# A change to a kernel

A Trainium2 kernel in raw Bass. Each change is traced through the code before it is run; then its result is given, and at the end why.

## The inputs

From the reference program:

~~~python
D_MODEL = 1024
BATCH = 1
SEQ = 256
DEPTH = 1
MLA_HEADS = 8
MLA_NOPE = 64
MLA_ROPE = 32
MLA_V = 64
MLA_QK = MLA_NOPE + MLA_ROPE
MLA_Q_RANK = 256
MLA_KV_RANK = 128
RET_HEADS = 4
RET_DK = 64
RET_DV = 128
CHUNK = 128
Q_BLOCK = 128
D_FF = 4 * D_MODEL
ROPE_BASE = 10000.0
EPS = 1e-5
MLA_WIDTH = MLA_HEADS * MLA_V
RET_WIDTH = RET_HEADS * RET_DV
MIX_WIDTH = MLA_WIDTH + RET_WIDTH
ALPHA = (2.0 * DEPTH) ** 0.25
BETA = (8.0 * DEPTH) ** -0.25
IN_SPLITS = (MLA_Q_RANK, MLA_KV_RANK, MLA_ROPE,
             RET_HEADS * RET_DK, RET_HEADS * RET_DK, RET_WIDTH, RET_WIDTH)
IN_WIDTH = sum(IN_SPLITS)
IN_OFFSETS = tuple(int(v) for v in np.cumsum(IN_SPLITS)[:-1])
N_META = 16
DN_HEADS = 4
DN_HEAD_DIM = 128
DN_WIDTH = DN_HEADS * DN_HEAD_DIM
DN_CONV = 4
DN_CHUNK = 64
SB_HEADS = 8
SB_HEAD_DIM = 64
SB_WIDTH = SB_HEADS * SB_HEAD_DIM
SB_BLOCK = 128
N_BRANCH = 2
IN_COLS = 4 * DN_WIDTH + 2 * DN_HEADS + 3 * SB_WIDTH + N_BRANCH * D_MODEL
COL_DN_V0 = 2 * DN_WIDTH
def setup_inputs(seed=0):
    out = dict(first_inputs(seed))
    for name, value in second_inputs(seed + 1).items():
        if name != "x":
            out[name + "_2"] = value
    return out
def setup_inputs(seed=0):
    import zlib
    import numpy as np
    out = dict(_drawn_inputs(seed))
    spreads = {}
    factors = {'b_ada': 5.507,
     'mla_q_norm': 8.0,
     'w_uq': 5.159,
     'mla_kv_norm': 8.0,
     'ret_gn_g': 8.0,
     'ret_gn_b': 33.669,
     'ln2_b': 2.765,
     'meta_tokens_2': 4.302,
     'b_gate_2': 8.0,
     'dn_a_log_2': 4.862,
     'dn_norm_g_2': 8.0,
     'ln1_b_2': 2.687,
     'router_group_b_2': 28.537,
     'router_expert_b_2': 32.023,
     'ln2_b_2': 2.852}
    for name, (base, spread) in spreads.items():
        noise = np.random.default_rng([zlib.crc32(name.encode()), seed]).standard_normal(out[name].shape)
        drawn = base * np.exp(spread * noise) if base else spread * noise
        out[name] = __import__('jax').numpy.asarray(drawn.astype(out[name].dtype))
    for name, factor in factors.items():
        out[name] = (out[name] * factor).astype(out[name].dtype)
    return out
~~~

## The kernel

This version passes the check below. Parts that the changes do not touch are left out, as marked.

~~~python
from collections import namedtuple
from contextlib import ExitStack
import numpy as np
import concourse.bass as bass
from concourse import mybir
ALU = mybir.AluOpType
ACT = mybir.ActivationFunctionType
AX = mybir.AxisListType.X
F32 = mybir.dt.float32
I32 = mybir.dt.int32
P = 128
DM = 1024
KD = DM // P
T = 2
NT = T * P
EPS = 1e-5
ALPHA = 2.0 ** 0.25
# ... lines 18 to 22 left out
RH, RDK, RDV = 4, 64, 128
# ... lines 24 to 27 left out
META = 16
# ... lines 29 to 43 left out
AT = chunk_plan()
FIXED = 6
BIG = 2
KNOWN = FIXED + 2
# ... lines 48 to 67 left out
FIXED_END = AT["experts"] + 3 * FIXED // 2 + KNOWN - FIXED
# ... lines 69 to 99 left out
def const_array():
# ... lines 101 to 109 left out
    lg = np.log(1.0 - 2.0 ** (-5.0 - np.arange(RH)))
    sc = RDK ** -0.5
# ... lines 112 to 144 left out
def build(nc, IN, out):
    ctx = ExitStack()
    with ctx:
# ... lines 148 to 161 left out
        S = namedtuple("Semaphores", names)(*[ctx.enter_context(nc.semaphore("s_" + n)) for n in names])
        landed = [S.landed0, S.landed1, S.landed2, S.landed3, S.landed4, S.landed5, S.landed6, S.landed7,
                  S.landed8, S.landed9, S.landed10]
        psum = ctx.enter_context(nc.psum_tensor("psum", [P, 8, 512], F32))
        ring = sb("ring", [P, RING, CH])
        cst = sb("cst", [P, CONST["end"][0]])
        col = sb("col", [P, COLS["end"][0]])
        rowB = sb("rowB", [P, 2, 2, DM])
        gnB = sb("gnB", [P, 2, RH * RDV])
        X = sb("X", [P, T, DM])
        hT = sb("hT", [P, KD, L2])
# ... lines 173 to 182 left out
        def arena(off, *shape):
            n = int(np.prod(shape))
            assert off + n <= SCR, (off, n)
            a = scr[:, off:off + n]
            if len(shape) == 2:
                return a.rearrange("p (a b) -> p a b", b=shape[1])
            if len(shape) == 3:
                return a.rearrange("p (a b c) -> p a b c", b=shape[1], c=shape[2])
            return a
        stat = small[:, 0:24].rearrange("p (t n s) -> p t n s", t=2, s=6)
        mv = small[:, 24:28].rearrange("p (t s) -> p t s", s=2)
# ... lines 194 to 250 left out
        SK = scr[:, 16896:17664].rearrange("p (j n q) -> p j n q", j=2, n=3)
# ... lines 252 to 286 left out
        b_ = lambda n: psum[:, n, :]
# ... lines 288 to 295 left out
        def tr_count(i, t):
            return 2 * (i - 1) + t + 1
# ... lines 298 to 331 left out
        def group_wait(eng, g):
            if ends_chunk(g):
                eng.wait_ge(S.used, GROUPS[g][0] + 1)
            else:
                eng.wait_ge(S.g2_mm, EARLY + sum(not ends_chunk(n) for n in range(g + 1)))
        def tok(t):
            return slice(0, META) if t == 2 else slice(META + t * P, META + (t + 1) * P)
# ... lines 339 to 360 left out
        def zk_at(h):
            return psum[:, ZB[h % 4], 0:384]
        osT = arena(10276 + 5 * 1088, 4, NT)
# ... lines 364 to 369 stand in the diff
        side_before = EARLY - 1 + sum(not ends_chunk(g) for g in range(len(GROUPS)))
        def side_wait(eng, i):
            if i == 0:
                eng.wait_ge(S.g2_mm, EARLY)
            elif i % 4 == 3:
                eng.wait_ge(S.used, AT["dn_z"] + i // 4 + 1)
            else:
                eng.wait_ge(S.g2_mm, side_before + 3 * (i // 4) + i % 4 + 1)
        def pe_side(pe, mm, i, ks=range(KD)):
            n = AT["dn_z"] + i // 4
            if i % 4 == 0:
                landed_wait(pe, n)
            earlier = [j for j in range(i) if SIDE_BANK[j] == SIDE_BANK[i]]
            if earlier:
                pe.wait_ge(S.side_ev, earlier[-1] + 1)
            w = ring_at(n).rearrange("p (k n) -> p k n", k=KD)
            o = psum[:, SIDE_BANK[i], 0:NT]
            for k in ks:
                if i < 4:
                    last = mm(o, hT[:, k, tok(i // 2)], w[:, k, (i % 2) * NT:(i % 2 + 1) * NT],
# ... lines 390 to 393 left out
            if KD - 1 in ks:
                last.then_inc(S.used if i % 4 == 3 else S.g2_mm, 1)
        def act_side(act, i):
# ... lines 397 to 403 left out
            ins.then_inc(S.side_ev, 1)
        def pe_second(pe, mm, transposes, out_proj, raw_transposes, keep_warm):
            tr = nc.tensor.transpose
            landed_wait(pe, AT["sb_qkv"] + 2)
# ... lines 408 to 422 left out
            for g, (n, m, form) in enumerate(GROUPS):
                if g == 0 or ends_chunk(g - 1):
                    landed_wait(pe, n)
# ... lines 426 to 441 left out
                last.then_inc(S.used if ends_chunk(g) else S.g2_mm, 1)
# ... lines 443 to 467 left out
            for t, b in enumerate((3, 7, 4)):
                if t == 0:
                    pe.wait_ge(S.side_ev, 1)
# ... lines 471 to 476 left out
            pe.wait_ge(S.side_ev, 4)
# ... lines 478 to 484 left out
            pe.wait_ge(S.side_ev, 5)
# ... lines 486 to 514 left out
            pe.wait_ge(S.side_ev, 7)
# ... lines 516 to 521 left out
            pe.wait_ge(S.side_ev, 10)
# ... lines 523 to 535 left out
            pe.wait_ge(S.side_ev, 12)
# ... lines 537 to 640 left out
            pe.wait_ge(S.side_ev, 15)
# ... lines 642 to 670 left out
            pe.wait_ge(S.side_ev, 16)
# ... lines 672 to 690 left out
            def branch(i, m, o, src):
# ... lines 692 to 694 left out
                last.then_inc(S.br_mm if m < KD - 1 else S.used, 1)
            def delta_branch(m):
                if m == 0:
                    landed_wait(pe, AT["branch"])
                if m == 1:
                    pe.wait_ge(S.side_ev, N_SIDE)
# ... lines 701 to 713 left out
            pe.wait_ge(S.side_ev, 18)
# ... lines 715 to 735 left out
            landed_wait(pe, AT["branch"] + 1)
            for m in range(KD):
                branch(1, m, psum[:, ZB[m // 2], m % 2 * NT:(m % 2 + 1) * NT], osT)
            pe.wait_ge(S.rt_x, 2)
# ... lines 740 to 746 stand in the diff
            act.wait_ge(S.g2_mm, 1)
            sc.copy(sbv[:, 0, :], b_(6)).then_inc(S.g2_ev, 1)
            act_side(act, 0)
            act.wait_ge(S.in_dn, 48)
# ... lines 751 to 754 left out
            def evac(g):
                group_wait(act, g)
                b = psum[:, g % 4, :]
                if g < 12:
                    ins = sc.copy(raw[:, g, 3:3 + L2], b[:, 0:L2])
                elif g < 20:
                    ins = sc.activation(sbT[:, g - 12, :], b[:, 0:L2], ACT.Copy, scale=SD ** -0.5 if g < 16 else 1.0)
                elif g < 21:
                    ins = sc.copy(sbv[:, 1, :], b)
                else:
                    ins = sc.copy(sbvm[:, :, :].rearrange("p a d -> p (a d)"), b[:, 0:P])
                ins.then_inc(S.g2_ev, 1)
            def norm_roots(first):
                for i in range(first, first + 4):
# ... lines 769 to 807 left out
            sc.copy(M2[0:META, 1024:1088], psum[0:META, 5, 0:64]).then_inc(S.rd_a, 1)
# ... lines 809 to 818 left out
            sc.copy(x8(M6)[HIGH, :, HIGH], two(0)[HIGH, :, HIGH]).then_inc(S.rd_a, 1)
# ... lines 820 to 852 left out
            log_keep(1)
            act_side(act, 19)
            weights(1)
# ... lines 856 to 869 stand in the diff
            act_experts(act, link, ln_sqrt)
        def dve_second(dve, v, link, chain, residual, normalise, to_hT, proj_wait):
            for a in (ba, dN, kdN):
# ... lines 873 to 938 left out
            v.tensor_tensor(kdN[0:META, 2, :], psum[0:META, 6, META - 1:64:META], dN[0:META, 2, :],
                            ALU.subtract).then_inc(S.dnp, 1)
# ... lines 941 to 952 left out
            for t in range(3):
                r = slice(0, META) if t == 2 else slice(0, P)
                n = META if t == 2 else P
                src = psum[r, t, :].rearrange("p (h d) -> p h d", d=P)
# ... lines 957 to 986 left out
            for r, n in ((1, 3), (2, 6), (3, 8)):
# ... lines 988 to 990 left out
                if r == 2:
                    dve.wait_ge(S.side_ev, 4)
# ... lines 993 to 1070 left out
            def branch_wait(i, m):
                if m < KD - 1:
                    dve.wait_ge(S.br_mm, i * (KD - 1) + m + 1)
                else:
                    dve.wait_ge(S.used, AT["branch"] + i + 1)
            def delta_branch_out(m):
                branch_wait(0, m)
                v.tensor_tensor(mrg[:, m, :], psum[:, 7 if m % 2 == 0 else 3, 0:NT], gat[:, m, :], ALU.mult)\
# ... lines 1079 to 1087 left out
            dve.wait_ge(S.side_ev, 4 + KD)
# ... lines 1089 to 1093 left out
            z_evac(0)
            delta_branch_out(2)
            keep(1, 3)
            keep(1, 4)
# ... lines 1098 to 1108 stand in the diff
            last.then_inc(S.rt_x, 1)
            dve.wait_ge(S.side_ev, N_SIDE + 1)
            for q in range(4):
                branch_wait(1, 2 * q + 1)
                v.tensor_tensor(mtmp[:, q % 2], b_(ZB[q]).rearrange("p (a b) -> p a b", a=2),
                                gat[:, 8 + 2 * q:10 + 2 * q, :], ALU.mult).then_inc(S.mg, 1)
                dve.wait_ge(S.mg, KD + q + 1)
# ... lines 1116 to 1134 stand in the diff
            link(v.scalar_tensor_tensor(X[:, 1, :], X[:, 1, :], mv[:, 1, 0:1], rowB[:, 0, 0, :], ALU.subtract, ALU.mult))
            dve.wait_ge(S.ln_s, ln_count(5, 1))
            link(v.reciprocal(rstd[:, 1:2], sd[:, 1:2]))
            def shift_rows(half):
                f = slice(half * 512, (half + 1) * 512)
                return v.scalar_tensor_tensor(X[:, 1, f], X[:, 1, f], rstd[:, 1:2], rowB[:, 0, 1, f], ALU.mult, ALU.add)
            shift_rows(0).then_inc(S.xn, 1)
            dve_experts(dve, v, link, chain, shift_rows)
        def pool_tail(pool, link, affine, rows):
            pool.wait_ge(S.on, 1)
            pool.dma_start(Rw, IN["router_w"].rearrange("p (k n) -> p k n", k=KD)).then_inc(S.in_rt, 16)
            pool.dma_start(rb, IN["router_b"].partition_broadcast(P)).then_inc(S.in_rt, 16)
            pool.wait_ge(S.in_rt, 32)
            pool.wait_ge(S.zo, 2)
            nc.gpsimd.tensor_tensor(RwG, Rw, V("g3").unsqueeze(2).broadcast_to([P, KD, 36]), ALU.mult)
            nc.gpsimd.tensor_tensor(RwB, Rw, V("b3").unsqueeze(2).broadcast_to([P, KD, 36]), ALU.mult).then_inc(S.rt_x, 1)
            pool.wait_ge(S.mgd, 4)
            rows(4, 0, S.in_row0)
            pool.dma_start(gain_rows, IN["rows"][5].rearrange("a (b n) -> (a b) n", n=NT)).then_inc(S.in_row1, 16)
            pool.wait_ge(S.in_row0, 48)
            pool.wait_ge(S.xn_tr, tr_count(4, 0))
            link(nc.gpsimd.tensor_tensor(X[:, 0, :], X[:, 0, :], rowB[:, 0, 0, :], ALU.mult))
# ... lines 1157 to 1163 stand in the diff
            pool_experts(pool, link, affine)
        gain_rows = sm2[0:8, 128:128 + NT]
# ... lines 1166 to 1175 stand in the diff
            return arena(off, T, *shape)
        lg = rt(0, NG)
        every = arena(8, T * NG, EG)
        gmx, ohg, gex, gsum = rt(80, 1), rt(84, NG), rt(92, NG), rt(100, 1)
        oh1, oh2, both_oh = (arena(5504 + 64 * n, T * NG, EG) for n in range(3))
        m1, m2, tall = (arena(104 + 8 * n, T * NG, 1) for n in range(3))
# ... lines 1182 to 1220 left out
        yg = rowB[:, 0, 0, :]
# ... lines 1222 to 1224 left out
        first = arena(6688, T, P)
# ... lines 1226 to 1232 left out
        last_row = [arena(n, 512) for n in (0, 512, 1312, 5408)]
        extra_slot = [arena(6944 + CH * n, CH) for n in range(WHOLE - RING)]
        combB = arena(1824, 2, NT)
        eg_s = rowB[:, 0, 0, :].rearrange("p (a b) -> p a b", a=2)
# ... lines 1237 to 1259 stand in the diff
                last = mm(counts, C("ones"), mem[:, t, :], start=(t == 0), stop=(t == T - 1))
            last.then_inc(S.lg_mm, 1)
            mm(psum[:, 5, 0:NE], C("sbmul"), mem[:, 0, :], start=True, stop=True)
# ... lines 1263 to 1267 left out
            last.then_inc(S.lg_mm, 1)
            keep_warm(6, 2)
            def rank_products():
                pe.wait_ge(S.cmb, 3)
                mm(psum[0:1, 5, ORDER_AT:ORDER_AT + RANKED], C("num")[0:RANKED, 0:1], at_rank, start=True, stop=True)
                mm(psum[:, 5, RANKS_AT:RANKS_AT + RANKED], C("ones")[0:RANKED, :], rank_diag, start=True, stop=True)\
                    .then_inc(S.lg_mm, 1)
# ... lines 1275 to 1292 left out
        def pe_gathered(pe, mm, keep_warm, rank_products, last_gains):
# ... lines 1294 to 1304 left out
            def next_tokens():
# ... lines 1306 to 1308 left out
                last.then_inc(S.lg_mm, 1)
            def full_table():
# ... lines 1311 to 1313 left out
                last.then_inc(S.lg_mm, 1)
# ... lines 1315 to 1334 left out
            def gate_up(p):
                group = GROUPS_E[p]
                w = P // len(group)
                for e in group:
                    if GATE[e] != LAST_GATES[1]:
                        landed_wait(pe, GATE[e])
# ... lines 1341 to 1347 left out
                for k in range(KD):
                    if p == 0 and k == 4:
                        pe.wait_ge(S.xgv, 1)
                    if p == NP - 1 and k == KD // 2:
                        landed_wait(pe, LAST_GATES[1])
                    for i, e in enumerate(group):
                        last = mm(psum[i * w:(i + 1) * w, 2, :], xg[p % 2][:, k, i * w:(i + 1) * w],
                                  block_of(GATE[e], k), start=(k == 0), stop=(k == KD - 1))
                        if k == KD - 1:
                            last.then_inc(S.used, 1)
                    if p == 0 and k in (0, 1, 3, 5):
                        last.then_inc(S.lg_mm, 1)
# ... lines 1360 to 1389 left out
            def down(p, halves=(0, 1)):
                group = GROUPS_E[p]
                w = P // len(group)
                if p < NP - 1:
                    for e in group[::2]:
                        landed_wait(pe, DOWN[e])
# ... lines 1396 to 1398 left out
                for half in halves:
                    if p == NP - 1:
                        landed_wait(pe, DOWN[group[2 * half]])
                    for f in range(2):
                        for i, e in enumerate(group):
# ... lines 1404 to 1406 left out
                            if half == 1 and f == 1 and e % 2:
                                last.then_inc(S.used, 1)
# ... lines 1409 to 1430 left out
        def pe_dense(pe, mm):
# ... lines 1432 to 1435 left out
            last.then_inc(S.xn_tr, 1)
# ... lines 1437 to 1442 left out
            def down(s):
                e = TURNS[s]
                n = DOWN[e]
                landed_wait(pe, n)
                if e in GROUPS_E[-1]:
                    landed_wait(pe, n + 1 if e in GROUPS_E[-1][:2] else n - 1)
# ... lines 1449 to 1455 left out
                last.then_inc(S.used if e % 2 else S.d_mm, 1)
            def gate_up(s):
                e = TURNS[s]
                n = GATE[e]
                landed_wait(pe, n)
                if n == LAST_GATES[0]:
                    landed_wait(pe, LAST_GATES[1])
# ... lines 1463 to 1467 left out
                for i in range(2):
                    for f in range(2):
                        for k in range(KD):
# ... lines 1471 to 1473 left out
                            if s == 2 and i == f == k == 0:
                                last.then_inc(S.lg_mm, 5)
                last.then_inc(S.used, 1)
# ... lines 1477 to 1499 left out
        def gains_out(act, q):
            act.wait_ge(S.gains, q + 1)
            nc.scalar.copy(last_row[q], b_(3)).then_inc(S.gains_v, 1)
# ... lines 1503 to 1505 left out
        def act_gathered(act):
            def gathered(p):
                act.wait_ge(S.xg, p + 2 if p else 1)
                nc.scalar.copy(xg[p % 2][:, 0:4, :].rearrange("p k n -> p (k n)"), b_(0)).then_inc(S.xgv if p else S.eg, 1)
            gathered(0)
            for p in range(NP):
                act.wait_ge(S.used, GATE[GROUPS_E[p][-1]] + 1)
# ... lines 1513 to 1517 left out
                if p < NP - 1:
                    act.wait_ge(S.used, DOWN[GROUPS_E[p][-1]] + 1)
# ... lines 1520 to 1528 left out
        def act_dense(act):
            act.wait_ge(S.xn_tr, 10)
            nc.scalar.copy(hT[:, :, tok(1)], psum[:, 2:4, :].rearrange("p a (k n) -> p (a k) n", n=P)).then_inc(S.hT, 1)
            act.wait_ge(S.hrow, 32)
            for s, e in enumerate(TURNS):
# ... lines 1534 to 1536 left out
                nc.scalar.copy(combB[:, e % 2, :], psum[:, 2 * (e % 2), 0:NT]).then_inc(S.cB_ev, 1)
                act.wait_ge(S.used, GATE[e] + 1)
                nc.scalar.activation(eg_s[:, e % 2, :], b_(2 * (e % 2)), ACT.Silu).then_inc(S.eg, 1)
            for q in range(4):
                gains_out(act, q)
        def dve_experts(dve, v, link, chain, shift_rows):
# ... lines 1543 to 1550 stand in the diff
            link(v.scalar_tensor_tensor(by_tile[:, 1, :], raw_logits[:, NG:36], rstd[:, 1:2], shift[:, NG:36],
                                        ALU.mult, ALU.add))
            gl = lg[:, :, :]
            def group_choice():
                yield v.tensor_reduce(gmx, gl, AX, ALU.max)
                yield v.tensor_tensor(ohg, gl, gmx.broadcast_to([P, T, NG]), ALU.is_equal)
                yield v.tensor_tensor(ohg, ohg, C("tie", 0, NG).unsqueeze(1).broadcast_to([P, T, NG]), ALU.mult)
                yield v.tensor_reduce(tq, ohg, AX, ALU.max)
                yield v.tensor_tensor(ohg, ohg, tq.broadcast_to([P, T, NG]), ALU.is_equal)
                yield v.tensor_tensor(gex, gl, gmx.broadcast_to([P, T, NG]), ALU.subtract)
            def first_max(x, mx, oh, other):
# ... lines 1562 to 1564 left out
                link(v.tensor_tensor(oh, x, mx.broadcast_to([P, T * NG, EG]), ALU.is_equal))
                next(other, None)
                link(v.tensor_tensor(oh, oh, C("tie", 0, EG).unsqueeze(1).broadcast_to([P, T * NG, EG]), ALU.mult))
# ... lines 1568 to 1570 left out
                link(v.tensor_tensor(oh, oh, tall.broadcast_to([P, T * NG, EG]), ALU.is_equal))
# ... lines 1572 to 1580 left out
            v.tensor_tensor(mem[:, :, :].rearrange("p t (g e) -> p (t g) e", g=NG), both_oh,
                            in_group.broadcast_to([P, T * NG, EG]), ALU.mult).then_inc(S.cmb, 1)
# ... lines 1583 to 1599 left out
            dve.wait_ge(S.lg_mm, 4)
# ... lines 1601 to 1605 left out
            dve.wait_ge(S.lg_mm, 5)
# ... lines 1607 to 1640 left out
            dve.wait_ge(S.lg_mm, 6)
# ... lines 1642 to 1669 left out
            def mean_and_gain(t):
                link(half_stats(t, 1))
                v.bn_aggr(mv[:, t, :], stat[:, t, :, :].rearrange("p n s -> p (n s)")).then_inc(S.ln_v, 1)
                dve.wait_ge(S.ln_v, ln_count(6, t))
# ... lines 1674 to 1702 left out
        def dve_gathered(dve, v, choice_weights):
# ... lines 1704 to 1745 left out
            dve.wait_ge(S.lg_mm, 9)
# ... lines 1747 to 1755 left out
            def picks(p):
                shift = past[:, 12:16]
# ... lines 1758 to 1769 left out
            for p in range(NP):
# ... lines 1771 to 1777 left out
                if p >= 2:
                    dve.wait_ge(S.used, DOWN[GROUPS_E[p - 2][-1]] + 1)
                v.tensor_copy(turned[p % 2], psum[:, 3, 0:256]).then_inc(S.cTv, 1)
                if p == 0:
                    dve.wait_ge(S.lg_mm, 12)
# ... lines 1783 to 1788 left out
                dve.wait_ge(S.used, DOWN[GROUPS_E[p][-1]] + 1)
# ... lines 1790 to 1827 left out
        def pool_dense(pool):
            for s in range(NE):
                pool.wait_ge(S.eu, s + 1)
                pool.wait_ge(S.cB_ev, s + 1)
                if s >= 4:
                    if s % 2:
                        pool.wait_ge(S.used, DOWN[TURNS[s - 4]] + 1)
# ... lines 1835 to 1852 left out
        def ring_at(n):
            assert slots[n] < WHOLE
            return ring[:, slots[n], :] if slots[n] < RING else extra_slot[slots[n] - RING]
# ... lines 1856 to 1878 left out
        def landed_wait(eng, n):
            eng.wait_ge(landed[slots[n]], sum(16 * transfers(m) for m in range(n + 1) if slots[m] == slots[n]))
        @block.sync
        def _(sp):
            sp.dma_start(X[:, :, :], IN["x"].rearrange("(t p) d -> p t d", p=P)).then_inc(S.in_x, 16)
            sp.dma_start(C("ident"), IN["consts"][:, 0:P]).then_inc(S.in_cst, 16)
            sp.dma_start(crow, IN["c_row"]).then_inc(S.in_cst, 16)
            sp.dma_start(col[:, :], IN["cols"]).then_inc(S.in_col, 16)
# ... lines 1887 to 1891 left out
            def pieces():
                a, b = PIECED
                sp.wait_ge(S.perm, 1)
                first_gate, second_gate = expert(gate_of[a]), expert(gate_of[b])
                for i, (lo, hi) in enumerate(SLOT_PIECES):
                    if i < 4:
                        sp.wait_ge(S.lg_mm, (7, 8, 10, 11)[i])
                    else:
                        sp.wait_ge(S.used, AT["experts"] + 2)
# ... lines 1901 to 1903 left out
            def last_downs():
                numbers = [expert(e) for e in GROUPS_E[-1]]
                for half in range(2):
                    for e, number in zip(GROUPS_E[-1], numbers):
                        a = (e % 2) * (CH // 2) + half * (CH // 4)
                        sp.dma_start(ring_at(DOWN[e])[:, a:a + CH // 4],
                                     IN["downs"][bass.ds(number, 1), :, half * (CH // 4):(half + 1) * (CH // 4)])\
                            .then_inc(landed[slots[LAST_DOWN[half]]], 16)
            def last_gates():
                numbers = [expert(gate_of[n]) for n in LAST_GATES]
                for half in range(2):
                    f = slice(half * (CH // 2), (half + 1) * (CH // 2))
                    for n, number in zip(LAST_GATES, numbers):
                        sp.dma_start(ring_at(n)[:, f], IN["gates"][bass.ds(number, 1), :, f])\
                            .then_inc(landed[slots[LAST_GATES[half]]], 16)
            for n in LOADS:
# ... lines 1920 to 1923 left out
                if n == 2:
                    sp.dma_start(metaX, IN["meta"]).then_inc(S.in_meta, 16)
                earlier = [m for m in range(n) if slots[m] == slots[n]]
                if earlier:
                    sp.wait_ge(S.used, earlier[-1] + 1)
# ... lines 1929 to 1934 stand in the diff
                                sp.wait_ge(S.cmb, 1)
                            elif i == 2:
                                sp.wait_ge(S.affine, 4)
                                sp.wait_ge(S.afv, 1)
                            elif i == 3:
                                sp.wait_ge(S.perm, 1)
                        sp.dma_start(words, IN["stream"][n][:, a * 512:b * 512]).then_inc(landed[slots[n]], 16)
# ... lines 1942 to 1947 left out
                elif n in gate_of:
                    g = expert(gate_of[n])
                    for words, a, b in parts(n):
                        sp.dma_start(words, IN["gates"][bass.ds(g, 1), :, a * 512:b * 512]).then_inc(landed[slots[n]], 16)
# ... lines 1952 to 1964 left out
            for n in range(2 * T):
                t, f = n // 2, slice(n % 2 * 512, (n % 2 + 1) * 512)
                sp.wait_ge(S.xn, 10 + n + 1)
                sp.dma_start(out[t * P:(t + 1) * P, f], X[:, t, f]).then_inc(S.out_done, 16)
            sp.wait_ge(S.out_done, 16 * 2 * T)
        @block.gpsimd
        def _(pool):
            chain = [0]
            def link(ins):
                chain[0] += 1
                ins.then_inc(S.pool, 1)
                pool.wait_ge(S.pool, chain[0])
            def rows(i, buf, sem):
                pool.dma_start(rowB[:, buf, :, :], IN["rows"][i].partition_broadcast(P)).then_inc(sem, 16)
            pool.dma_start(posi[:, :], IN["pos"]).then_inc(S.in_pos, 16)
            landed_wait(pool, AT["head"])
            pool.dma_start(cst[:, P:], IN["consts"][:, P:]).then_inc(S.in_pos, 16)
            def affine(i, count):
                buf = i % 2
                pool.wait_ge((S.in_row0, S.in_row1)[buf], 16 * (i // 2 + 1))
                pool.wait_ge(S.xn_tr, tr_count(count, 1))
# ... lines 1986 to 1988 left out
                nc.gpsimd.tensor_tensor(X[:, :, :], X[:, :, :], b, ALU.add).then_inc(S.affine, 1)
            pool.wait_ge(S.used, 5)
# ... lines 1991 to 2024 left out
            pool.wait_ge(S.xn_tr, tr_count(2, 1))
            for n, op in enumerate((ALU.mult, ALU.add)):
                for m in range(KD):
                    f = slice(m * P, (m + 1) * P)
                    last = nc.gpsimd.tensor_tensor(X[:, :, f], X[:, :, f], rowB[:, 1, n:n + 1, f].broadcast_to([P, T, P]), op)
# ... lines 2030 to 2037 left out
        def _(pe):
# ... lines 2039 to 2043 left out
            def transposes(i, first=0, end=T):
                for t in range(first, end):
                    if i == 2 and t == 1:
                        ada(10)
                        pe.wait_ge(S.y_read, 1)
                        ada(11, 0, 5)
                    elif i not in (1, 4) and t == 1:
                        keep_warm(4, 3)
                    pe.wait_ge(S.xn, xn_count(i, t))
                    for k in range(KD):
# ... lines 2054 to 2078 stand in the diff
                last.then_inc(S.xn_tr, 1)
            def ada(c, first=0, end=KD):
                n = ada_chunk(c)
                if first == 0:
                    landed_wait(pe, n)
                w = ring_at(n).rearrange("p (k m q j) -> p k q m j", k=KD, m=4, q=4)
                for k in range(first, end):
# ... lines 2086 to 2089 left out
                if end == KD:
                    last.then_inc(S.used, 1)
# ... lines 2092 to 2097 left out
            def proj(k, c, t):
                a, b = PROJ[c]
                return mm(psum[:, 2 * c + t, 0:b - a], hT[:, k, tok(t)], ring_at(AT["head"] + k)[:, 2048 + a:2048 + b],
                          start=(k == 0), stop=(k == KD - 1))
            TAIL = 6
            for k in range(TAIL):
                landed_wait(pe, AT["head"] + k)
# ... lines 2105 to 2108 left out
                last.then_inc(S.used, 1)
            def proj_tail(c):
                for t in range(T):
                    for k in range(TAIL, KD):
                        if c == PROJ_ORDER[0] and t == 0:
                            landed_wait(pe, AT["head"] + k)
                        pe.wait_ge(S.hk, k + 1)
                        last = proj(k, c, t)
                        if c == PROJ_ORDER[-1] and t == 1:
                            last.then_inc(S.used, 1)
# ... lines 2119 to 2262 left out
            for half in range(2):
                landed_wait(pe, AT["w_out"] + half)
# ... lines 2265 to 2272 left out
            w_out(0, 0, b_(4)).then_inc(S.yh, 1)
            pe.wait_ge(S.mod_ev, 6)
            w_out(0, 1, b_(5)).then_inc(S.yh, 1)
            gate_rows(0, 16, 2)
            w_out(1, 0, b_(6)).then_inc(S.used, 1)
            w_out(1, 1, psum[:, 7, 0:256], slice(0, 256))
            transposes(2, 0, 1)
            w_out(1, 1, psum[:, 4, 0:256], slice(256, 512)).then_inc(S.used, 1)
            transposes(2, 1)
            ada(11, 5)
            def ff1(f):
                n = AT["ffn"]
                if f == 0:
                    landed_wait(pe, n)
# ... lines 2287 to 2295 left out
                last.then_inc(S.used if f == 3 else S.ff_mm, 1)
            def first_product(j, i, frees=False):
# ... lines 2298 to 2303 left out
                for k in range(4):
                    last = mm(psum[:, 0, at * P:(at + 1) * P], lhsT[:, k, :], rhs[:, k, :],
                              start=(k == 0), stop=(k == 3))
                    if k == 0 and frees:
                        last.then_inc(S.used, 1)
                return last
            def ff2(j, products):
                n = ff2_chunk(j // 2)
                landed_wait(pe, n)
# ... lines 2313 to 2316 left out
                S1, S2, S3, S4 = SK[:, j % 2, 0, :], SK[:, j % 2, 1, :], SK3[:, j % 8, :], SK[:, j % 2, 2, :]
                T1, T2, T3, T4 = TWK[j % 2][0], TWK[j % 2][1], TK[:, j % 8, 0, :], TK[:, j % 8, 1, :]
                for i in products:
# ... lines 2320 to 2323 left out
                    if j == FT // 2 - 1:
                        last.then_inc(S.yh, 1)
# ... lines 2326 to 2329 left out
            for j in range(FIRST, FT // 2):
# ... lines 2331 to 2333 left out
                landed_wait(pe, ff1_chunk(j // 2))
# ... lines 2335 to 2355 left out
                if j % 2:
                    last.then_inc(S.used, 1)
# ... lines 2358 to 2360 left out
            for i in (7, 4):
                for j in range(8, 16):
# ... lines 2363 to 2365 left out
                    if i == 7 and j == 8:
                        last.then_inc(S.used, 1)
            pe_second(pe, mm, transposes, out_proj, raw_transposes, keep_warm)
        @block.scalar
        def _(act):
            chain = [0]
            def link(ins):
                chain[0] += 1
                ins.then_inc(S.act, 1)
                act.wait_ge(S.act, chain[0])
            def ln_sqrt(i, t):
                act.wait_ge(S.ln_v, ln_count(i, t))
                nc.scalar.activation(sd[:, t:t + 1], mv[:, t, 1:2], ACT.Sqrt, bias=epsc).then_inc(S.ln_s, 1)
            def features(i, t, ks, A1, B1):
                act.wait_ge(S.xn_tr, tr_count(i, t))
# ... lines 2381 to 2394 left out
            for t in range(T):
                act.wait_ge(S.xn_tr, tr_count(1, t))
# ... lines 2397 to 2407 left out
            nc.scalar.activation(sd[0:META, 0:1], mv[0:META, 0, 1:2], ACT.Sqrt, bias=epsc[0:META]).then_inc(S.meta_s, 1)
# ... lines 2409 to 2414 left out
            nc.scalar.copy(rqk[:, 1, :], b_(3)).then_inc(S.pj_ev_a, 1)
            act.wait_ge(S.pj_mm, 4)
            nc.scalar.copy(pj[:, 1, :], psum[:, 1, 0:416]).then_inc(S.pj_ev_a, 1)
# ... lines 2418 to 2516 left out
        def _(dve):
            chain = [0]
            def link(ins):
                chain[0] += 1
                ins.then_inc(S.dve, 1)
                dve.wait_ge(S.dve, chain[0])
# ... lines 2523 to 2528 left out
            def normalise(i, t, rows=None):
                dve.wait_ge(S.ln_s, ln_count(i, t))
                link(v.reciprocal(rstd[:, t:t + 1], sd[:, t:t + 1]))
                if rows is None:
                    v.tensor_scalar(X[:, t, :], X[:, t, :], mv[:, t, 0:1], rstd[:, t:t + 1],
                                    ALU.subtract, ALU.mult).then_inc(S.xn, 1)
                else:
                    link(v.scalar_tensor_tensor(X[:, t, :], X[:, t, :], mv[:, t, 0:1], rows[:, 0, :],
                                                ALU.subtract, ALU.mult))
                    v.scalar_tensor_tensor(X[:, t, :], X[:, t, :], rstd[:, t:t + 1], rows[:, 1, :],
                                           ALU.mult, ALU.add).then_inc(S.xn, 1)
# ... lines 2540 to 2703 left out
            def residual(t, gate, y_wait, alpha=ALPHA):
                for half in range(2):
                    y_wait(t, half)
                    f = slice(half * 512, (half + 1) * 512)
                    y = b_(4 + 2 * t + half)
                    if gate is not None:
                        link(v.tensor_tensor(Sb2[:, t, f], y, gtB[:, gate, f], ALU.mult))
                        y = Sb2[:, t, f]
                    link(v.scalar_tensor_tensor(X[:, t, f], X[:, t, f], alpha, y, ALU.mult, ALU.add))
                    last = v.bn_stats(stat[:, t, half, :], X[:, t, f])
                link(last)
                v.bn_aggr(mv[:, t, :], stat[:, t, :, :].rearrange("p n s -> p (n s)")).then_inc(S.ln_v, 1)
            def proj_wait(name, count):
                def wait(t, half):
                    if t == 0:
                        dve.wait_ge(S.yh, count + half)
                    else:
                        dve.wait_ge(S.used, AT[name] + half + 1)
                return wait
# ... lines 2723 to 2774 left out
            def token_sums(j):
                dve.wait_ge(S.ff_sq, 2 * j + 2 if j < FIRST else 2 * FIRST + j - FIRST + 1)
                (a11, a21), (a12, a22) = [[fTr[:, (2 * j + k) % 16, h * P:(h + 1) * P] for h in range(2)] for k in range(2)]
                S1, S2, S3, S4 = SK[:, j % 2, 0, :], SK[:, j % 2, 1, :], SK3[:, j % 8, :], SK[:, j % 2, 2, :]
# ... lines 2779 to 2952 left out
~~~

## The check

Each version is built for the chip and then run in the instruction-level simulator with its race detector on. The run must end, and the outputs must be finite and agree with the reference within bounds. A version can fail by a data race, a semaphore race, a deadlock, NaN or inf, wrong values, a read of memory that it has not written, or a refusal by the build. The simulator fills memory that was never written with NaN and refuses most reads of bytes that still belong to an earlier tile.

## Change 1, to the kernel above

~~~diff
--- before.py
+++ after.py
@@ -364,6 +364,12 @@
         gat = rowB[:, :, :, :].rearrange("p a b d -> p (a b d)").rearrange("p (g n) -> p g n", n=NT)
         mrg = arena(0, 8, NT)
         mtmp = arena(12452, 2, 2, NT)
+        TA, TB = arena(2048, 4, 512), arena(4096, 4, 512)
+        S1, S2, S3, S4 = (hT[:, 4 * (n % 2):4 * (n % 2) + 4, META + P * (n // 2):META + P * (n // 2 + 1)] for n in range(4))
+        OUT_BANK = {1: 4, 2: 0, 6: 2, 5: 6, 3: 1, 7: 4, 4: 7}
+        upper = rowB[:, 1, 0, 0:512]
+        def w_half(half):
+            return ring_at(AT["w_out2"] + half).rearrange("p (k n) -> p k n", k=KD)
         SIDE_BANK = [7, 2, 0, 1, 5, 6, 3, 7, 6, 7, 6, 7, 6, 7, 6, 7, 3, 7, 3, 3]
         N_SIDE = 4 + 2 * KD
         RAW_FROM = 16
@@ -740,7 +746,7 @@
             pe.wait_ge(S.mg, KD)
             mm(psum[:, 3, 0:72], C("ones"), router_sums.rearrange("p a n -> p (a n)"), start=True, stop=True)\
                 .then_inc(S.lg_mm, 1)
-            out_proj("w_out2", mrg, 5, S.mgd)
+            out_proj()
             pe_experts(pe, mm, raw_transposes, keep_warm)
         def act_second(act, link, ln_sqrt, act_hT):
             sc = nc.scalar
@@ -856,14 +862,16 @@
             act.wait_ge(S.side_ev, N_SIDE)
             late = gat[:, RAW_FROM - 4:2 * KD, :]
             sc.activation(late, late, ACT.Sigmoid).then_inc(S.side_ev, 1)
+            act.wait_ge(S.mgd, 6)
+            sc.copy(upper, b_(OUT_BANK[1])).then_inc(S.side_ev, 1)
             ln_sqrt(5, 0)
             act.wait_ge(S.xn_tr, tr_count(4, 0))
             for k in range(KD):
                 last = sc.activation(hT[:, k, tok(0)], psum[:, k // 4, (k % 4) * P:(k % 4 + 1) * P],
                                      ACT.Identity, bias=V("b3", k, k + 1), scale=V("g3", k, k + 1))
             last.then_inc(S.hT0, 1)
-            for half in range(2):
-                act.wait_ge(S.xn_tr, tr_count(4, 1) + half)
+            for half in (1, 0):
+                act.wait_ge(S.xn_tr, tr_count(4, 1) + 1 - half)
                 sc.copy(hT[:, 4 * half:4 * half + 4, tok(1)], b_(2 + half).rearrange("p (k n) -> p k n", n=P))\
                     .then_inc(S.hT, 1)
             ln_sqrt(5, 1)
@@ -1098,11 +1106,20 @@
             delta_branch_out(3)
             for j in range(4):
                 mask(1, j)
+            for half in range(2):
+                landed_wait(dve, AT["w_out2"] + half)
+            w0, w1 = w_half(0), w_half(1)
+            def first_sum(j):
+                return v.tensor_tensor(TA[:, j, :], w1[:, 2 * j, :], w0[:, 2 * j, :], ALU.subtract)
             delta_branch_out(4)
+            first_sum(0)
             delta_branch_out(5)
+            first_sum(1)
             delta_branch_out(6)
+            first_sum(2)
             z_evac(1)
             delta_branch_out(7)
+            link(first_sum(3))
             dve.wait_ge(S.rt_x, 1)
             for n, rows in enumerate((RwG, RwB)):
                 last = v.tensor_reduce(router_sums[:, n, :], rows.rearrange("p k n -> p n k"), AX, ALU.add)
@@ -1116,19 +1133,65 @@
                 v.tensor_tensor(mrg[:, 2 * q:2 * q + 2, :], mrg[:, 2 * q:2 * q + 2, :], mtmp[:, q % 2],
                                 ALU.add).then_inc(S.mgd, 1)
             dve.wait_ge(S.affine, 3)
-            residual(0, None, proj_wait("w_out2", 10))
-            normalise(5, 0)
+            dve.wait_ge(S.mgd, 4)
+            even, odd = mrg[:, 0::2, :], mrg[:, 1::2, :]
+            link(v.tensor_tensor(S1, even[:, :, P:NT], odd[:, :, P:NT], ALU.add))
+            link(v.tensor_tensor(S2, S1, even[:, :, 0:P], ALU.subtract))
+            def second_sum(j):
+                v.tensor_tensor(TB[:, j, :], w1[:, 2 * j + 1, :], TA[:, j, :], ALU.subtract).then_inc(S.mgd, 1)
+            def with_product(t, half, n, alpha=1.0):
+                f = slice(half * 512, (half + 1) * 512)
+                return v.scalar_tensor_tensor(X[:, t, f], X[:, t, f], alpha, b_(OUT_BANK[n]), ALU.mult, ALU.add)
+            def with_upper(t, half, alpha=ALPHA):
+                f = slice(half * 512, (half + 1) * 512)
+                return v.scalar_tensor_tensor(X[:, t, f], X[:, t, f], alpha, upper, ALU.mult, ALU.add)
+            def statistics(t, half):
+                return v.bn_stats(stat[:, t, half, :], X[:, t, half * 512:(half + 1) * 512])
+            def spread_of(t):
+                v.bn_aggr(mv[:, t, :], stat[:, t, :, :].rearrange("p n s -> p (n s)")).then_inc(S.ln_v, 1)
+            second_sum(0)
+            dve.wait_ge(S.yh, 10)
+            with_product(0, 0, 1, ALPHA).then_inc(S.mgd, 1)
+            for j in range(1, 4):
+                second_sum(j)
+            v.tensor_tensor(S4, odd[:, :, 0:P], S2, ALU.subtract).then_inc(S.mgd, 1)
+            v.tensor_tensor(S3, even[:, :, 0:P], even[:, :, P:NT], ALU.subtract).then_inc(S.mgd, 1)
             dve.wait_ge(S.lg_mm, 1)
             v.tensor_scalar(less_mean, psum[:, 3, 0:36], -1.0, None, ALU.mult)
-            link(v.tensor_tensor(shift, psum[:, 3, 36:72], rb, ALU.add))
-            for half in range(2):
-                f = slice(half * 512, (half + 1) * 512)
-                dve.wait_ge(S.used, AT["w_out2"] + half + 1)
-                v.scalar_tensor_tensor(X[:, 1, f], X[:, 1, f], ALPHA, b_(6 + half), ALU.mult, ALU.add).then_inc(S.y_read, 1)
-                dve.wait_ge(S.y_read, half + 2)
-                last = v.bn_stats(stat[:, 1, half, :], X[:, 1, f])
-            link(last)
-            v.bn_aggr(mv[:, 1, :], stat[:, 1, :, :].rearrange("p n s -> p (n s)")).then_inc(S.ln_v, 1)
+            v.tensor_tensor(shift, psum[:, 3, 36:72], rb, ALU.add)
+            dve.wait_ge(S.mgd, 11)
+            dve.wait_ge(S.yh, 11)
+            link(with_product(0, 0, 2))
+            statistics(0, 0)
+            dve.wait_ge(S.yh, 12)
+            dve.wait_ge(S.side_ev, N_SIDE + 2)
+            v.tensor_tensor(upper, upper, b_(OUT_BANK[6]), ALU.add).then_inc(S.mgd, 1)
+            for j in range(4):
+                last = v.tensor_tensor(TB[:, j, :], w0[:, 2 * j + 1, :], TB[:, j, :], ALU.subtract)
+            last.then_inc(S.mgd, 1)
+            dve.wait_ge(S.yh, 13)
+            for j in range(4):
+                v.tensor_tensor(TA[:, j, :], w1[:, 2 * j + 1, :], w1[:, 2 * j, :], ALU.subtract).then_inc(S.mgd, 1)
+            dve.wait_ge(S.mgd, 17)
+            link(with_upper(0, 1))
+            link(with_product(0, 1, 5))
+            dve.wait_ge(S.yh, 14)
+            link(with_product(0, 1, 3))
+            link(statistics(0, 1))
+            spread_of(0)
+            with_product(1, 1, 5, ALPHA)
+            normalise(5, 0)
+            dve.wait_ge(S.yh, 15)
+            link(v.tensor_tensor(upper, upper, b_(OUT_BANK[7]), ALU.add))
+            with_upper(1, 1, 1.0).then_inc(S.y_read, 1)
+            with_upper(1, 0)
+            dve.wait_ge(S.y_read, 2)
+            link(statistics(1, 1))
+            dve.wait_ge(S.yh, 16)
+            with_product(1, 0, 4).then_inc(S.y_read, 1)
+            dve.wait_ge(S.y_read, 3)
+            link(statistics(1, 0))
+            spread_of(1)
             dve.wait_ge(S.ln_v, ln_count(5, 1))
             dve.wait_ge(S.in_row0, 48)
             dve.wait_ge(S.xn_tr, tr_count(4, 1) + 1)
@@ -1157,7 +1220,7 @@
             nc.gpsimd.tensor_tensor(X[:, 0, :], X[:, 0, :], rowB[:, 0, 1, :], ALU.add).then_inc(S.affine, 1)
             pool.wait_ge(S.affine, 4)
             pool.dma_start(hrows[0:P], X[:, 0, :]).then_inc(S.hrow, 16)
-            pool.wait_ge(S.used, AT["w_out2"] + 2)
+            pool.wait_ge(S.lg_mm, 3)
             link(nc.gpsimd.memset(xr[0], 0.0))
             pool.wait_ge(S.afv, 1)
             pool.dma_start(hrows[P:NT], X[:, 1, :]).then_inc(S.hrow, 16)
@@ -1166,10 +1229,10 @@
         lay = gnB[:, :, :].rearrange("p a b -> p (a b)")
         Rw = lay[:, 0:288].rearrange("p (k n) -> p k n", k=KD)
         rb = lay[:, 288:324]
-        RwG, RwB = (arena(4896 + 288 * n, KD, 36) for n in range(2))
-        router_sums = arena(5480, 2, 36)
-        less_mean, shift = arena(5700, 36), arena(5736, 36)
-        raw_logits = arena(5780, 36)
+        RwG, RwB = (arena(6180 + 288 * n, KD, 36) for n in range(2))
+        router_sums = arena(6756, 2, 36)
+        less_mean, shift = arena(6828, 36), arena(6864, 36)
+        raw_logits = arena(6900, 36)
         alpha_i = sm2[:, 0:128]
         NG, EG = 4, NE // 4
         def rt(off, *shape):
@@ -1237,23 +1300,23 @@
         eh_s = eg_s
         hid = arena(4896, 4, 512)
         def pe_experts(pe, mm, raw_transposes, keep_warm):
-            def logits(t, ks):
+            def logits(t, ks, first, final):
                 for k in ks:
                     if t == 0:
-                        last = mm(psum[:, 5, 0:36], hT[:, k, tok(0)], Rw[:, k, :], start=(k == 0), stop=(k == KD - 1))
+                        last = mm(psum[:, 1, 0:36], hT[:, k, tok(0)], Rw[:, k, :], start=(k == first), stop=(k == final))
                     else:
-                        last = mm(psum[:, 4, 0:36], hT[:, k, tok(1)], RwG[:, k, :], start=(k == 0), stop=(k == KD - 1))
-                if KD - 1 in ks:
+                        last = mm(psum[:, 4, 0:36], hT[:, k, tok(1)], RwG[:, k, :], start=(k == first), stop=(k == final))
+                if final in ks:
                     last.then_inc(S.lg_mm, 1)
             pe.wait_ge(S.in_rt, 32)
             pe.wait_ge(S.hT0, 3)
-            logits(0, range(4))
-            raw_transposes(1)
-            logits(0, range(4, KD))
+            logits(0, range(4), 0, 7)
+            raw_transposes(0)
+            logits(0, range(4, KD), 0, 7)
             pe.wait_ge(S.hT, 5)
-            logits(1, range(4))
+            logits(1, range(4, KD), 4, 3)
             pe.wait_ge(S.hT, 6)
-            logits(1, range(4, KD))
+            logits(1, range(4), 4, 3)
             keep_warm(6, 5)
             pe.wait_ge(S.cmb, 1)
             for t in range(T):
@@ -1543,8 +1606,8 @@
             dve.wait_ge(S.lg_mm, 2)
             dve.wait_ge(S.in_rt, 32)
             by_tile = every.rearrange("p (t g) e -> p t (g e)", t=T)
-            v.tensor_tensor(lg[:, 0, :], psum[:, 5, 0:NG], rb[:, 0:NG], ALU.add)
-            v.tensor_tensor(by_tile[:, 0, :], psum[:, 5, NG:36], rb[:, NG:36], ALU.add)
+            v.tensor_tensor(lg[:, 0, :], psum[:, 1, 0:NG], rb[:, 0:NG], ALU.add)
+            v.tensor_tensor(by_tile[:, 0, :], psum[:, 1, NG:36], rb[:, NG:36], ALU.add)
             dve.wait_ge(S.lg_mm, 3)
             link(v.scalar_tensor_tensor(raw_logits, less_mean, mv[:, 1, 0:1], psum[:, 4, 0:36], ALU.mult, ALU.add))
             v.scalar_tensor_tensor(lg[:, 1, :], raw_logits[:, 0:NG], rstd[:, 1:2], shift[:, 0:NG], ALU.mult, ALU.add)
@@ -1929,6 +1992,8 @@
                 if n == AT["experts"] + RING - 1:
                     sp.wait_ge(S.mgd, 4)
                 if n < FIXED_END:
+                    if n == FIXED_END - 2:
+                        sp.wait_ge(S.y_read, 3)
                     for i, (words, a, b) in enumerate(parts(n)):
                         if n == FIXED_END - 1:
                             if i == 1:
@@ -2054,25 +2119,31 @@
                         last = nc.tensor.transpose(psum[:, 2 * t + k // 4, (k % 4) * P:(k % 4 + 1) * P],
                                                    X[:, t, k * P:(k + 1) * P], C("ident"))
                     last.then_inc(S.xn_tr, 1)
-            def out_proj(name, src, norm, pairs):
+            def out_product(n, left, right, ready=None):
+                for j in range(4):
+                    if ready:
+                        pe.wait_ge(S.mgd, ready[j])
+                    last = mm(b_(OUT_BANK[n]), left(j), right(j), start=(j == 0), stop=(j == 3))
+                    if n == 7 and j < 2:
+                        last.then_inc(S.used, 1)
+                    if n == 4 and j == 0:
+                        transposes(5, 0, 1)
+                    if n == 4 and j == 2:
+                        raw_transposes(1)
+                last.then_inc(S.yh, 1)
+            def out_proj():
                 for half in range(2):
-                    landed_wait(pe, AT[name] + half)
-                for t in range(T):
-                    for half in range(2):
-                        last_one = t == 1 and half == 1
-                        if last_one:
-                            transposes(norm, 0, 1)
-                        w = ring_at(AT[name] + half).rearrange("p (k n) -> p k n", k=KD)
-                        for k in range(KD):
-                            if t == 0 and half == 0 and k % 2 == 0:
-                                pe.wait_ge(pairs, k // 2 + 1)
-                            if last_one and k == 4:
-                                raw_transposes(0)
-                            last = mm(b_(4 + 2 * t + half), src[:, k, t * P:(t + 1) * P], w[:, k, :],
-                                      start=(k == 0), stop=(k == KD - 1))
-                        last.then_inc(S.yh if t == 0 else S.used, 1)
+                    landed_wait(pe, AT["w_out2"] + half)
+                w0, w1 = w_half(0), w_half(1)
+                out_product(1, lambda j: mrg[:, 2 * j, 0:P], lambda j: w0[:, 2 * j, :], (1, 2, 3, 4))
+                out_product(2, lambda j: mrg[:, 2 * j + 1, 0:P], lambda j: w0[:, 2 * j + 1, :])
+                out_product(6, lambda j: S2[:, j, :], lambda j: TB[:, j, :], (5, 7, 8, 9))
+                out_product(5, lambda j: S1[:, j, :], lambda j: TA[:, j, :])
+                out_product(3, lambda j: S4[:, j, :], lambda j: w1[:, 2 * j + 1, :], (10, 10, 10, 10))
+                out_product(7, lambda j: S3[:, j, :], lambda j: TA[:, j, :], (14, 15, 16, 17))
+                out_product(4, lambda j: mrg[:, 2 * j + 1, P:NT], lambda j: TB[:, j, :])
             def raw_transposes(half):
-                pe.wait_ge(S.y_read, half + 2)
+                pe.wait_ge(S.y_read, 3 - half)
                 for k in range(4 * half, 4 * half + 4):
                     last = nc.tensor.transpose(psum[:, 2 + half, (k % 4) * P:(k % 4 + 1) * P],
                                                X[:, 1, k * P:(k + 1) * P], C("ident"))
~~~

### Trace

1. The hunks in order.
- Names: TA = scr 2048..4095, TB = 4096..6143, S1..S4 as views of hT, OUT_BANK, `upper` = rowB[:,1,0,0:512], `w_half`.
- PE: `out_proj()` replaces the plain projection.
- ACT: waits mgd 6, copies bank 4 to `upper`, increments side_ev; the hT copies now run half 1, then half 0.
- DVE: w_out2 landed waits and `first_sum` among the `delta_branch_out` calls, before the second branch; a new Strassen-Winograd sequence on mgd, yh, y_read, ln_v.
- Pool: the wait before `memset(xr[0])` becomes lg_mm 3. Router scratch moves to 6180..6935.
- `logits` gets a new order; token tile 0 goes to bank 1.
- Sync: y_read 3 before chunk FIXED_END-2.
- PE: `out_product`, `raw_transposes` wait reversed.

2. Algebra. Let A11 = even k tile 0, A12 = odd tile 0, A21 = even tile 1, A22 = odd tile 1; B11 = w0 even, B21 = w0 odd, B12 = w1 even, B22 = w1 odd. S1 = A21+A22, S2 = S1-A11, S3 = A11-A21, S4 = A12-S2. TA first is B12-B11 = T1, TB = B22-T1 = T2. Later TB = B21-T2 = -T4, and TA = B22-B12 = T3. Products: P1 = A11·B11, P2 = A12·B21, P6 = S2·T2, P5 = S1·T1, P3 = S4·B22, P7 = S3·T3, P4 = A22·(B21-T2).
C11 = P1+P2. U2 = P1+P6. C12 = U2+P5+P3. U3 = U2+P7. C21 = U3+A22(B21-T2). C22 = U3+P5. The code matches: X[0,0] takes P1, P2; X[0,1] takes upper (P1+P6), P5, P3; X[1,1] takes P5 and upper+P7; X[1,0] takes upper then P4. Alpha appears once per block. Values are right.

3. mgd counting. The four branch increments give 1..4. second_sum(0) gives 5, X[0,0] with P1 gives 6, second_sum 1..3 give 7, 8, 9, S4 gives 10, S3 gives 11, upper+P6 gives 12, the last of the TB rewrite 13, TA rewrites 14..17. PE waits (5,7,8,9), 10, and 14..17 fit. All come from DVE in order, so no wait can be met by another increment. ACT waits mgd 6 before reading bank 4: DVE read bank 4 and completed, so the readers are apart.

4. Is P6 given S2? S2 is linked before second_sum(0), so mgd 5 covers it. P5 reads S1 (linked) and TA from `first_sum`: the first three lack increments, the last is linked, and DVE completes in order. P5 follows mgd 9. P3's wait 10 covers S4. P7's 14 covers S3 at 11. P4 reads TB: 13 is below 17, covered. Does S4 read S2, linked earlier: yes.

5. Rewrite hazards. The TB rewrite needs P6 finished: `dve.wait_ge(S.yh, 12)`. With out_proj giving yh 10 (P1), 11, 12 (P6), 13 (P5), 14 (P3), 15 (P7), 16 (P4), the wait holds, and base 9 agrees with old `proj_wait("w_out2", 10)`. The TA rewrite waits yh 13. TB rewrite in-place reads TB written by second_sum; `dve.wait_ge(S.mgd, 11)` covers that. second_sum reads TA, linked. The w0 reads by DVE finish before ring slot reuse? Used increments come from P7's j 0 and 1, after mgd 14 and 15, so w0's last DVE read (13) is done. w1: the TA rewrites j=0..3 read w1. The second used increment, at P7 j = 1, frees w1 after mgd 15, whereas DVE reads of w1 for j=2 and 3 end at 16 and 17.

6. Which used count frees w1? Two increments: j=0 frees w_out2 half 0, j=1 frees half 1. A later load into w1's slot waits used = AT["w_out2"]+2, reached when P7's j=1 matmul completes, which needs mgd 15 only. TA j=2, 3 read w1 in DVE with nothing ordering them before the load. The load into w1's slot is some later n. If that n is FIXED_END-2, the new line `sp.wait_ge(S.y_read, 3)` orders it, and y_read 3 follows all. FIXED_END = AT["experts"]+9+2 = +11-... : 3*6//2 = 9, KNOWN-FIXED = 2, so AT["experts"]+11, FIXED_END-2 is +9, FIXED_END-1 is +10. The RING is around 9 or fewer with `landed` of 11 slots (WHOLE 11). At RING slots, `n == AT["experts"]+RING-1` waits mgd 4, since that chunk lands beyond the ring in an extra slot or in the last ring slot. The extra slots start at 6944, so the router scratch ending 6936 stays just below.

7. What does FIXED_END-2 guard? Extra slots of CH words cover scr 6944 up. With w_out2 the last two chunks before experts (branch+2, +3) and RING slots, the chunks +0.. reuse older slots; w1 at AT-1 is reused by +RING-1 and w0 by +RING-2 under rotation, but the extra slots shift that. If RING is 9 and WHOLE is 11, the extra slots take two expert chunks, and w0 and w1 go to +9 and +10, that is FIXED_END-2 and FIXED_END-1. sync is in order, so y_read 3 before +9 also protects +10. The waits in FIXED_END-1 on cmb, affine, perm show that chunk sits in pieces over scratch. The slots table is left out, so the exact mapping cannot be closed; the added wait sits where a designed guard would. Is +RING-1 = +8 waiting mgd 4 then an extra slot over mtmp (12452..13475) or OUT scratch? TA and TB at 2048..6143 are outside 6944 up.

8. Deadlock through y_read 3? Loads before it do not depend on it; DVE reaching y_read 3 needs yh 16, that needs w_out2 landed and transposes(5,0,1), not chunk +9. Pool affine 3 is earlier. Fine.

9. PE banks. P1→4, P2→0, P6→2, P5→6, P3→1, P7→4, P4→7. P1's bank 4 was branch output? ZB and banks 7/3 serve branches. P1 begins on mgd 1, as before for bank 4. P2 writes bank 0, P6 bank 2, P3 bank 1 after mgd 4, when DVE has read every z bank. Bank 7 by P4: branches and side products on 7 are evacuated by side_ev and mgd 4. Bank 6: was used earlier as 4+2t too. P7 reuses bank 4 after X read (mgd 6) and the ACT copy to upper: DVE waits side_ev N_SIDE+2 before mgd 12, so mgd 14 covers it. Keep-warm writes bank 6 only later.

10. transposes(5,0,1) write banks 0 and 1 inside P4 (bank 7) and wait xn for tile 0, from normalise(5,0). P2's bank 0 was read before (linked), P3's bank 1 linked. Different banks from P4's open group. normalise needs ln_s from ACT's ln_sqrt(5,0), which needs ln_v; ACT placed after the upper copy: no cycle. raw_transposes(1) in P4 j=2 waits y_read 2 = `with_upper(1,1)`. Base: y_read 1 exists from the first block's `w_out` residual. It writes bank 3: DVE reads bank 3 for less_mean and shift earlier in order. raw_transposes(0) waits y_read 3 and writes bank 2, P6's bank, read by DVE long before. Good. P4's DVE read waits yh 16.

11. In-place chains: `with_product(1,1,5,ALPHA)` then normalise's wait and link, then upper link, then with_upper(1,1): separated by links. `with_upper(1,0)` lacks an increment, followed by y_read 2 wait and link(statistics), which completes it before with_product(1,0,4). `with_upper(0,1)` reads upper covered by mgd 17. statistics(0,0) without increment is followed by links. with_product(0,0,2) after mgd 11 covers X[0,0]. less_mean and shift have no own wait, but later links precede their use.

12. upper lives in rowB[:,1], which is gat's group 4..5 and later gain_rows? gat index: rowB[:,1] starts at 2048 words, index 8..15; `upper` is gat 8 and 9, read by q=0 of the second branch, complete at mgd 1..4. ACT writes after mgd 6. Late gat sigmoid touches 12..15. Later rows(5)? Pool's DMA at mgd 4 is rows(4,0) into buf 0; gain rows go to sm2. Closed.

13. hT writes by S1..S4: n=0 cols META..META+127 k 0-3, n=1 k 4-7, n=2, n=3 tile 1. hT's last readers are the side products, up to side_ev N_SIDE. DVE waits side_ev N_SIDE+1 first. ACT writes hT tile 0 after xn_tr(4,0), PE-ordered after P5, P6 and DVE's S4; tile 1, hT half 1 (S4) and half 0 (S3) after raw transposes: raw_transposes(1) comes at P4 j=2, after P3 and P7. ACT copies half 1 at tr_count+0, half 0 at +1. This matches.

14. logits(0) to bank 1 after transposes put tile 0 in bank 1: waits hT0 3, ACT having read it. logits(1) goes to bank 4 after P7 read: raw_transposes(0) waits y_read 3. k order 4..7 then 0..3, start k=4, stop k=3. lg_mm counts 2, 3 as before. logits(1) with hT 5 is half 1. Later rank mm uses bank 5 as before.

15. Router scratch 6180..6755, 6756..6827, 6828, 6864, 6900..6935. RwG is written by Pool after zo 2; `first` at arena 6688 overlaps RwG/RwB tail (6468..6755) and router_sums, less_mean, shift, raw_logits (6688..6943), and is written later once routing is done. Its old range overlaps TB, hence the move. Which live buffers stood at 6180..6935 when zo reached 2, and what stood in 2048..6143 when first_sum starts (mrg ends at 2048), is left out. The landed waits on extra_slot 0 at 6944 do not touch it. osT starts at 15716. xr memset now waits lg_mm 3 rather than used; on PE that product comes after P7 and P4, so the new wait is stronger.

16. Forecast: counts, algebra and bank reuse close; the riskiest new access is DVE's read of w1 at j=2, 3 after used frees it, closed by `sp.wait_ge(S.y_read, 3)` if the ring mapping is as in step 7. The remaining doubt is unseen arena lifetimes. A pass is more likely.

Verdict before the run: it passes the check (chance of passing: 73 in 100).

### Result

The version failed with a data race.

~~~text
RaceCondition: Single-core race (core 0)
WRITE(ring) without proper synchronization with prior op READ(ring) which is DVE instruction #808, but this WRITE is only synchronized with DVE instructions through #807. The current op is SDMA packets on HWDGE queue of SP (qSPDynamicHW) engines 0,1,2,3,4,5,6,7,8,9,10,11,12,13,14,15 (#62 on engine 0).
Prior Instruction I-8334 : DVE TensorTensor out=[dt.float32@scr_set+3072:[[23328, 128], [1, 512]]] in=[dt.float32@ring_set+10752:[[20480, 128], [1, 512]], dt.float32@ring_set+10240:[[20480, 128], [1, 512]]] op=AluOpType.subtract  update:S[s_mgd]++1
Current Instruction I-164 :  SP DMACopy wait:S[s_used]>=49 out=[dt.float32@ring_set+8192:[[20480, 128], [1, 4096]]] in=[dt.float32@in_stream_set+29884416:[[4096, 128], [1, 4096]]] queue=qSPDynamicHW mode=Copy oob_is_err=True cce_op=AluOpType.bypass single_packet=False ant_dge_precooked=True  update:S[s_landed2]+=16
~~~

## Trying a fix

Steps 5 and 6 found it: DVE #808 is the j=2 `TA` rewrite (mgd 16), reading w1 in slot 2, while `s_used>=49` follows mgd 15. Offset 29884416 is chunk 57, likely before FIXED_END-2, so `y_read` 3 comes too late. The freeing increment must follow mgd 17.

~~~diff
--- before.py
+++ after.py
@@ -2125,5 +2125,5 @@
                         pe.wait_ge(S.mgd, ready[j])
                     last = mm(b_(OUT_BANK[n]), left(j), right(j), start=(j == 0), stop=(j == 3))
-                    if n == 7 and j < 2:
+                    if n == 7 and j in (0, 3):
                         last.then_inc(S.used, 1)
                     if n == 4 and j == 0:
~~~

P7's j=3 matmul waits mgd 17, which follows all four `TA` rewrites, so used 49 now covers every DVE read of w1. The w0 increment stays at j=0, after mgd 14, past its last read at mgd 13. Still two increments, and no rewrite waits for the later one, so no cycle appears. The remaining risk is a second fault in unseen arena lifetimes or slot mappings that this race hid. Chance of passing: 79 in 100.

The patched version was refused by the build.

~~~text
AssertionError: I-3806: 2 semaphore updates (s_used, s_yh) on one instruction; bass accepts 1. The compiler would reject s_yh. Put s_yh on a later instruction.
  line 2439, in _: pe_second(pe, mm, transposes, out_proj, raw_transposes, keep_warm)
  line 749, in pe_second: out_proj()
  line 2143, in out_proj: out_product(7, lambda j: S3[:, j, :], lambda j: TA[:, j, :], (14, 15, 16, 17))
  line 2133, in out_product: last.then_inc(S.yh, 1)
~~~

### A second try, on top of the first

The run shows that the first try's patch fell short: the build refused it, so the race was not tested again and its cause stands. The message names `s_used` and `s_yh` on one instruction, from `out_product(7, ...)`. P7 has four matmuls, j=0 to 3. With `j in (0, 3)` the j=3 matmul takes `last.then_inc(S.used, 1)`, and after the loop `last.then_inc(S.yh, 1)` lands on the same one. The freeing increment therefore has to sit on an earlier matmul that nevertheless follows mgd 17. P7 waits 14, 15, 16, 17, so j=2 follows only 16, the very rewrite that raced, and j=3's rewrite would race next. Raising the wait at j=2 to 17 and moving the increment there supplies both. P7 itself reads `S3` and `TA`, not the ring, so freeing w1 before its last matmul is safe.

~~~diff
--- before.py
+++ after.py
@@ -2125,5 +2125,5 @@
                         pe.wait_ge(S.mgd, ready[j])
                     last = mm(b_(OUT_BANK[n]), left(j), right(j), start=(j == 0), stop=(j == 3))
-                    if n == 7 and j in (0, 3):
+                    if n == 7 and j in (0, 2):
                         last.then_inc(S.used, 1)
                     if n == 4 and j == 0:
@@ -2141,5 +2141,5 @@
                 out_product(5, lambda j: S1[:, j, :], lambda j: TA[:, j, :])
                 out_product(3, lambda j: S4[:, j, :], lambda j: w1[:, 2 * j + 1, :], (10, 10, 10, 10))
-                out_product(7, lambda j: S3[:, j, :], lambda j: TA[:, j, :], (14, 15, 16, 17))
+                out_product(7, lambda j: S3[:, j, :], lambda j: TA[:, j, :], (14, 15, 17, 17))
                 out_product(4, lambda j: mrg[:, 2 * j + 1, P:NT], lambda j: TB[:, j, :])
             def raw_transposes(half):
~~~

Each P7 matmul now carries at most one increment: used at j=0 and j=2, yh at j=3. Used 49 follows mgd 17 and so every DVE read of w1; used 48 follows mgd 14, past w0's last read at 13. The wait right before the four `TA` rewrites is yh 13, from P5, and no wait ahead of it on DVE needs P7, so the earlier wait for 17 closes no cycle. What remains is a fault in unseen arena or slot lifetimes that the race hid. Chance of passing: 80 in 100.

The patched version passed the check.

The pass confirms that `used` at P7's j = 2, after `mgd` 17, ends the race, and that each P7 matmul now carries at most one increment; no chip ran it. The patch cures the fault and keeps the change. It gives up one overlap: P7's third matmul now waits for the fourth `TA` rewrite too. An SP wait for `mgd` 17 before the DMA that refills `w1` would also do. The second try's "has to sit on an earlier matmul" was too strong: P4's j = 0 matmul comes after P7 on PE, so after `mgd` 17, carries no other increment, and could have freed `w1` without the earlier wait. The first try called chunk 57 only likely to precede FIXED_END-2, a reading that rests on left-out lines.

## Why change 1 failed

The rule comes from the code: `sp.wait_ge(S.used, earlier[-1] + 1)`, or another wait on SP ahead of the refill, must imply that every reader of the slot is done. Before the change PE alone read `w_out2` in the lines printed, and `used` followed the last matmul of each half. The Trainium skill's architecture overview calls unsynchronised access to the same memory a real hazard. A chip could therefore feed new bytes into `TA`, though no chip run shows it.

The trace in hindsight. Step 6 found the fault, and step 7 then dropped it by assuming "If RING is 9" and that the slot's next chunk is FIXED_END-2 or later. No printed line gave that. The message shows a ring row of 20480 words, which is 5 slots of 4096. Step 6's "WHOLE 11" and step 7's two extra slots were unsupported as well: the message gives a scratch row of 23328 words, and six extra slots of 4096 words from 6944, as WHOLE 11 with RING 5 would need, do not fit in it; at most four do.

The DMA's source offset 29884416 divided by 128·4096 is chunk 57. With AT["experts"] = 49, likely since `used` 49 is `AT["w_out2"] + 2`, the added `sp.wait_ge(S.y_read, 3)` sits at chunk 58, one too late. A wait on SP protects only the transfers behind it.

Saying that the guard "sits where a designed guard would" was trust, not a check. Step 16 rested on the same assumption. The patched version leaves that guard where it was and passes, because `used` itself now covers DVE's last read of `w1`.

To carry over. When a change adds a second engine as reader of a ring slot, check that the increment which frees the slot comes after that engine's last read. Credit a guard elsewhere only if it is proved to wait for that read and to precede the first refill of that slot.
